# A change to a kernel

A Trainium2 kernel in raw Bass. Each change is traced through the code before it is run; then its result is given, and at the end why.

## The inputs

From the reference program:

~~~python
D_MODEL = 1024
BATCH = 1
SEQ = 1024
DEPTH = 1
DEC_BATCH = 8
DEC_SEQ = 8
PAST_LEN = 1024
PAGE_SIZE = 128
M_HEADS = 4
M_DK = 128
M_DV = 128
M_QK_WIDTH = M_HEADS * M_DK
M_WIDTH = M_HEADS * M_DV
MLSTM_CHUNK = 64
A_GROUPS = ((128, 1), (512, 4), (2048, 16))
A_HPG = 4
A_HD = 64
A_HEADS = len(A_GROUPS) * A_HPG
A_WIDTH = A_HEADS * A_HD
A_OUT_WIDTH = A_HPG * A_HD
A_BLOCK = 128
ROPE_THETA = 10000.0
D_FF = 2816
EPS = 1e-6
COL_SIZES = (M_QK_WIDTH, M_QK_WIDTH, M_WIDTH, M_HEADS, M_HEADS, M_WIDTH,
             A_WIDTH, A_WIDTH, A_WIDTH, D_MODEL, D_MODEL)
D_IN = sum(COL_SIZES)
kernel_name = "mlstm_dilated_swa_gated_macaron_step"
F32 = jnp.float32
_drawn_inputs = setup_inputs
def setup_inputs(seed: int = 0) -> dict:
    key = jax.random.key(seed)
    ks = jax.random.split(key, 32)
    def nrm(k, shape, scale):
        return jax.random.normal(k, shape, F32) * scale
    def gain(k, shape):
        return 1.0 + 0.02 * jax.random.normal(k, shape, F32)
    win_shape = lambda w: (DEPTH, DEC_BATCH, min(w, PAST_LEN), 2, A_HPG, A_HD)
    return {
        "x_prompt": nrm(ks[0], (BATCH, SEQ, D_MODEL), 1.0),
        "x_sample": nrm(ks[1], (DEC_BATCH, DEC_SEQ, D_MODEL), 1.0),
        "state_mlstm_C": nrm(ks[2], (DEPTH, DEC_BATCH, M_HEADS, M_DV, M_DK), 0.5),
        "state_mlstm_n": nrm(ks[3], (DEPTH, DEC_BATCH, M_HEADS, M_DK), 0.5),
        "state_mlstm_m": nrm(ks[4], (DEPTH, DEC_BATCH, M_HEADS), 1.0),
        "cache_win128_kv": nrm(ks[5], win_shape(A_GROUPS[0][0]), 1.0),
        "cache_win512_kv": nrm(ks[6], win_shape(A_GROUPS[1][0]), 1.0),
        "cache_win2048_kv": nrm(ks[7], win_shape(A_GROUPS[2][0]), 1.0),
        "g_ffn1": gain(ks[8], (DEPTH, D_MODEL)),
        "w1_gate": nrm(ks[9], (DEPTH, D_MODEL, D_FF), D_MODEL ** -0.5),
        "w1_up": nrm(ks[10], (DEPTH, D_MODEL, D_FF), D_MODEL ** -0.5),
        "w1_down": nrm(ks[11], (DEPTH, D_FF, D_MODEL), D_FF ** -0.5),
        "g_mix": gain(ks[12], (DEPTH, D_MODEL)),
        "w_in": nrm(ks[13], (DEPTH, D_MODEL, D_IN), D_MODEL ** -0.5),
        "b_igate": nrm(ks[14], (DEPTH, M_HEADS), 0.1),
        "b_fgate": 3.0 + 3.0 * jax.random.uniform(ks[15], (DEPTH, M_HEADS), F32),
        "g_mhead": gain(ks[16], (DEPTH, M_WIDTH)),
        "w_up_m": nrm(ks[17], (DEPTH, M_WIDTH, D_MODEL), M_WIDTH ** -0.5),
        "w_up_a": nrm(ks[18], (DEPTH, A_OUT_WIDTH, D_MODEL), A_OUT_WIDTH ** -0.5),
        "w_out": nrm(ks[19], (DEPTH, D_MODEL, D_MODEL), D_MODEL ** -0.5),
        "g_ffn2": gain(ks[20], (DEPTH, D_MODEL)),
        "w2_gate": nrm(ks[21], (DEPTH, D_MODEL, D_FF), D_MODEL ** -0.5),
        "w2_up": nrm(ks[22], (DEPTH, D_MODEL, D_FF), D_MODEL ** -0.5),
        "w2_down": nrm(ks[23], (DEPTH, D_FF, D_MODEL), D_FF ** -0.5),
        "g_final": gain(ks[24], (D_MODEL,)),
    }
def setup_inputs(seed=0):
    import zlib
    import numpy as np
    out = dict(_drawn_inputs(seed))
    spreads = {}
    factors = {'g_ffn1': 4.366,
     'g_mhead': 48.738,
     'g_ffn2': 7.614,
     'g_final': 8.134,
     'cache_win128_kv': 8.0,
     'cache_win512_kv': 8.0,
     'cache_win2048_kv': 8.0,
     'w_up_a': 4.216}
    for name, (base, spread) in spreads.items():
        noise = np.random.default_rng([zlib.crc32(name.encode()), seed]).standard_normal(out[name].shape)
        drawn = base * np.exp(spread * noise) if base else spread * noise
        out[name] = jnp.asarray(drawn.astype(out[name].dtype))
    for name, factor in factors.items():
        out[name] = (out[name] * factor).astype(out[name].dtype)
    return out
~~~

## The kernel

This version passes the check below. Parts that the changes do not touch are left out, as marked.

~~~python
from contextlib import ExitStack
import numpy as np
import concourse.bass as bass
from concourse import mybir
F32 = mybir.dt.float32
F32R = mybir.dt.float32r
BF16 = mybir.dt.bfloat16
ALU = mybir.AluOpType
ACT = mybir.ActivationFunctionType
AX = mybir.AxisListType
P = 128
D = 1024
KT = D // P
SEQ, NB, T = 1024, 8, 8
SAMP = NB * T
TOK = SEQ + SAMP
F = 2816
FFN_ITERS = F // (2 * P)
CHUNKS = ((0, 384), (384, 384), (768, TOK - 768))
NC = len(CHUNKS)
H = 4
DK = 128
HD = 64
G = 3
NBLK = SEQ // P
# ... lines 26 to 36 left out
PU_UP = PU_F + 20 * NC
PU_FFN2 = PU_UP + KT * NC
AU_IF = 24 * FFN_ITERS
AU_V = AU_IF + NC
AU_OUT = AU_V + 5 * 9
AU_FFN2 = AU_OUT + KT * NC
AU_END = AU_FFN2 + 24 * FFN_ITERS
def v_unit(s, t):
    return AU_IF + 9 * s + t + (NC if s else 0)
def sums_bank(h, c):
    return 0 if h < H - 1 else 4 + c
# ... lines 48 to 51 left out
C_ONES, C_ID, C_G, C_GM, C_EPS, C_ONE, C_BI, C_BF, C_MS, C_N = 0, 128, 256, 288, 292, 293, 294, 295, 296, 297
M_CAUSAL, M_SAMPLE, M_BLOCK, M_N = 0, 128, 192, 200
A_BAND, A_PAIR, A_ID, A_SAMP, A_N = 0, 256, 384, 512, 512 + 1176
SROW = H * T
KEYS_S = 128 + 512 + 512 + 24
SC_WIDTH = (152, 512, 512)
SC_KEY = (0, 152, 664)
# ... lines 59 to 64 left out
    return out
UNITS = attention_units()
NU = len(UNITS)
# ... lines 68 to 74 stand in the diff
    zqko = dram("zqko", (12, P, TOK))
    zgate = dram("zgate", (16, P, TOK))
    qr = dram("qr", (G, 2, P, TOK))
    x_kept = dram("x_kept", (P, KT, TOK))
    vm = dram("vm", (TOK, H, DK + 1))
# ... lines 80 to 83 left out
    o_att = dram("o_att", (SEQ, G, H, HD + 2))
    ctx = ExitStack()
    with ctx:
        at = [16512]
        def place(name, shape, dt=F32, offset=None):
            size = int(np.prod(shape[1:])) * (2 if dt == BF16 else 4)
            size = -(-size // 32) * 32
            o = at[0] if offset is None else offset
            t = nc.alloc_sbuf_tensor_at(name, shape, dt, offset=o)
            if offset is None:
                at[0] += size
            return t
        def overlay(base):
            o = [base]
            def put(name, shape, dt=F32):
                t = place(name, shape, dt, o[0])
                o[0] += -(-int(np.prod(shape[1:])) * (2 if dt == BF16 else 4) // 32) * 32
                assert o[0] <= 229344, (name, o[0])
# ... lines 102 to 107 stand in the diff
        con = place("con", [P, C_N])
        idb = place("idb", [P, P], BF16)
        MIX = at[0]
        h_hi = place("h_hi", [P, KT, TOK], F32R)
        h_lo = place("h_lo", [P, KT, TOK], F32R)
        ACTS = at[0]
        act_hi = place("act_hi", [P, 2, TOK], F32R)
        act_lo = place("act_lo", [P, 2, TOK], F32R)
        TEMP = at[0]
        put = overlay(TEMP)
# ... lines 118 to 120 left out
        put = overlay(TEMP)
        stage = put("stage", [P, 2, 2, 384])
        svm = put("svm", [P, 2, 2, DK + 1])
        sva = put("sva", [P, 2, H, HD + 1])
        at[0] = TEMP + 10496
        silu = place("silu", [P, 2, 384])
        zif_s = place("zif_s", [8, NC, 384], F32, TEMP)
        assert at[0] <= 229344
        at[0] = TEMP + 10496 + 3072
# ... lines 130 to 134 left out
        assert at[0] <= 229344
        put = overlay(ACTS)
        cost = put("cost", [P, TOK])
        sint = put("sint", [P, TOK])
        W32 = P + T
# ... lines 140 to 152 left out
        put = overlay(MIX)
        qT, kT, nM, nm, v1, Wd, qw, hn, oT, Cs = ([] for _ in range(10))
        for s in range(2):
# ... lines 156 to 160 left out
            Cs.append(put(f"Cs{s}", [P, NB, DK + 1]))
        ss = put("ss", [P, TOK])
        Cp = put("Cp", [P, 2, DK + 1])
        kw = put("kw", [P, 2, DK])
        Pm = put("Pm", [P, 2, P])
        vex = put("vex", [SAMP, NB, DK + 1])
# ... lines 167 to 171 left out
        put = overlay(16512)
        aqk = put("aqk", [HD, 2, 2, H, SEQ])
        aq, ak = aqk[:, :, 0], aqk[:, :, 1]
        av = put("av", [P, 2, NBLK, H * (HD + 1)])
# ... lines 176 to 179 left out
        put = overlay(MIX)
        kc = [put("kc0", [P, 2, 1152])]
        vc = [put("vc0", [P, 9, H * (HD + 1)])]
        sqs = put("sqs", [P, G, 2, SAMP])
        sks = put("sks", [P, G, 2, SAMP])
        vnw = put("vnw", [G * T, NB, H * (HD + 1)])
        smk = put("smk", [SROW, KEYS_S])
        soT = put("soT", [HD, H, NB, T])
        kc += [put(f"kc{i}", [P, 2, 1152]) for i in (1, 2)]
        vc += [put("vc1", [P, 9, H * (HD + 1)])]
        put = overlay(16512)
        spx = put("spx", [SROW, 2, KEYS_S])
        sqb = put("sqb", [P, G, 2, NB, SROW])
        spt = put("spt", [P, 10, SROW])
        smb = put("smb", [SROW, KEYS_S], BF16)
# ... lines 195 to 202 left out
        put = overlay(ACTS)
        mx_hi = [put("mx_hi0", [P, 6, 384], F32R)]
        mx_lo = [put("mx_lo0", [P, 6, 384], F32R)]
# ... lines 206 to 212 stand in the diff
        bank = lambda b, w: ps[:, b, 0:w]
        sem = lambda name: ctx.enter_context(nc.semaphore(name))
        acc_free = sem("acc_free")
# ... lines 216 to 221 left out
        att_in = [sem(f"att_in{i}") for i in range(2)]
# ... lines 223 to 243 left out
        head_in = [sem(f"head_in{i}") for i in range(2)]
        late_in = [sem(f"late_in{i}") for i in range(2)]
        x_saved = sem("x_saved")
# ... lines 247 to 252 stand in the diff
        hi_split = sem("hi_split")
        hm_out = sem("hm_out")
        hn_ready = sem("hn_ready")
# ... lines 256 to 285 left out
        rs_read = sem("rs_read")
        rs_ready = sem("rs_ready")
        rstd_ready = sem("rstd_ready")
        s_const = sem("s_const")
# ... lines 290 to 307 left out
        sqb_ready = sem("sqb_ready")
# ... lines 309 to 331 left out
        def _(sp):
# ... lines 333 to 349 left out
            for j in range(3):
                slab_behind(S_F + j, j)
                a, w = CHUNKS[j]
                sp.dma_start(x_kept[:, :, a:a + w], x[:, :, a:a + w]).then_inc(x_saved, 16)
# ... lines 354 to 358 left out
            def load_keys(g):
                s = g % 2
                for half in range(2):
                    for dst, src in ((aq, qr), (ak, kr_out)):
                        sp.dma_start(dst[32 * half:32 * half + 32, s],
                                     src[g, half, :, 0:SEQ].rearrange("(h p) t -> p h t", h=H)).then_inc(att_in[s], 16)
# ... lines 365 to 376 left out
            sp.dma_start(gcol[0:SAMP, 8, :], rows[2, :, SEQ:TOK].rearrange("h p -> p h"), allow_slow_non_contiguous=True).then_inc(mix_const, 16)
            def load_head(h):
                s = h % 2
                for dst, src in ((nM[s][:], rows[0, h].unsqueeze(0).to_broadcast([P, TOK])),
                                 (kT[s][:], zqko[4 + h]), (qT[s][:], zqko[h]),
                                 (nm[s][:], rows[1, h].unsqueeze(0).to_broadcast([P, TOK])),
                                 (v1[s][:, 0:8], vm[0:SEQ, h].rearrange("(n p) e -> p n e", p=P)),
                                 (v1[s][0:SAMP, 8], vm[SEQ:TOK, h])):
# ... lines 385 to 387 left out
                for dst, src in ((Cs[s][:], state_in[h]), (oT[s][:], zqko[8 + h])):
                    sp.dma_start(dst, src).then_inc(late_in[s], 16)
# ... lines 390 to 402 stand in the diff
            load_keys(1)
            load_values(1)
            load_head(1)
            load_late(1)
            last_of = [max(u for u, x_ in enumerate(UNITS) if x_[0] == g) for g in range(G)]
            def store_outputs(u):
                g, blk, h0, nh, nk = UNITS[u]
                sp.wait_ge(o_ready, u + 1)
                o = o_att[:, g, h0:h0 + nh, :]
                src = ao[:, u % 2, 0:nh]
                if g == 0:
                    sp.dma_start(o[blk * P:(blk + 1) * P], src).then_inc(o_stored[u % 2], 16)
                elif g == 1:
                    r, qb = blk // 2, blk % 2
                    o = o.rearrange("(q p r) h e -> r q p h e", p=P, r=4)
                    sp.dma_start(o[r, qb], src).then_inc(o_stored[u % 2], 16)
                else:
                    sp.dma_start(o.rearrange("(i u) h e -> u i h e", u=8)[blk], src).then_inc(o_stored[u % 2], 16)
                if u == last_of[0]:
                    load_keys(2)
                    load_values(2)
# ... lines 424 to 431 left out
            def load_sample():
                load_keys_s(0)
                for half in range(2):
                    for r in range(2):
                        for dst, src in ((sqs, qr), (sks, kr_out)):
                            for g in range(G):
                                sp.dma_start(dst[64 * r + 32 * half:64 * r + 32 * half + 32, g],
                                             src[g, half, :, SEQ:TOK].rearrange("(p r d) t -> r d p t", p=2, r=2)[r]).then_inc(s_const, 16)
# ... lines 440 to 445 stand in the diff
                    sp.wait_ge(cp_ready, 8 * h)
                    sp.dma_start(c_out[h - 1], Cp[:, 0]).then_inc(cp_out, 16)
                    sp.wait_ge(hn_ready, 9 * h)
                    sp.wait_ge(cs_ready, 8 * h)
                    sp.dma_start(cs_out[h - 1], Cs[(h - 1) % 2][:]).then_inc(cs_outd, 16)
                    if h + 1 < H:
# ... lines 452 to 460 stand in the diff
                        sp.wait_ge(cs_outd, 16 * h)
                        load_late(h + 1)
                    else:
                        sp.wait_ge(cs_outd, 16 * h)
                        sp.dma_start(smk[:], amasks[0:SROW, A_SAMP:A_N]).then_inc(s_const, 16)
# ... lines 466 to 470 left out
            sp.dma_start(mix[H - 1], ss[:]).then_inc(hm_out, 16)
# ... lines 472 to 474 left out
            for s in range(2):
                sp.wait_ge(o_stored[s], 16 * len(UNITS[s::2]))
# ... lines 477 to 505 left out
            for h in range(H):
                sp.dma_start(mix[4 + h // 2, 64 * (h % 2):64 * (h % 2) + 64, SEQ:TOK],
# ... lines 508 to 511 left out
            for c in range(NC):
                a, w = CHUNKS[c]
                for d in range(KT):
                    n = KT * c + d
                    if n >= 2:
                        sp.wait_ge(sg_read, n - 1)
                    sp.dma_start(sgate[:, n % 2, :, 0:w],
# ... lines 519 to 528 stand in the diff
                for j in range(3):
                    slab_behind(3 * i + j, j)
            for c in range(NC):
                a, w = CHUNKS[c]
                for k in range(KT):
                    q = KT * c + k
# ... lines 535 to 550 left out
        def _(pe):
# ... lines 552 to 560 left out
            def norm_sums(n, c):
# ... lines 562 to 564 left out
                for k in range(KT):
                    q = 24 * n + 8 * c + k
                    pe.wait_ge(sq_ready, q + 1)
                    pe.matmul(bank(SUM_BANK[c], w), ones, sq[:, q % 2, 0:w], start=(k == 0), stop=(k == KT - 1)).then_inc(sq_free, 1)
# ... lines 569 to 571 left out
            def pair_unit(j, c, unit, par):
                a, w = CHUNKS[c]
                pe.wait_ge(pair_free, unit + 1)
                for half, full in ((0, gate_full), (1, up_full)):
                    products(bank(2 * par + half, w), lambda k: (
                        whi[:, j, (8 * half + k) * P:(8 * half + k + 1) * P],
                        wlo[:, j, (8 * half + k) * P:(8 * half + k + 1) * P],
                        h_hi[:, k, a:a + w], h_lo[:, k, a:a + w]), KT).then_inc(full, 1)
# ... lines 580 to 613 left out
            for s in range(5):
                j = (S_V + s) % 3
                pe.wait_ge(slab_ready, S_V + s + 1)
                for t in range(9):
# ... lines 618 to 622 left out
                    products(bank(4 + v % 4, 256), lambda k: (h_hi[:, k, a:a + P], h_lo[:, k, a:a + P],
                                                              whi[:, j, k * 256:(k + 1) * 256],
                                                              wlo[:, j, k * 256:(k + 1) * 256]), KT).then_inc(acc_full, 1)
# ... lines 626 to 629 left out
                if s == 0:
                    for c, (a, w) in enumerate(CHUNKS):
                        v = if_unit(c)
                        pe.wait_ge(acc_free, v + 1)
                        products(bank(4 + v % 4, w), lambda k: (
                            whi[:, S_IF % 3, k * 256:k * 256 + P], wlo[:, S_IF % 3, k * 256:k * 256 + P],
                            h_hi[:, k, a:a + w], h_lo[:, k, a:a + w]), KT).then_inc(acc_full, 1)
# ... lines 637 to 656 left out
            def scores(w):
                h, c, n, tok = where(w)
                s = h % 2
                if c == 0:
                    pe.wait_ge(head_in[s], HEAD_IN * (h // 2 + 1))
                if w == 0:
                    pe.wait_ge(pair_free, PU_UP + 2)
                    pe.wait_ge(acc_free, 4 + AU_OUT)
                else:
                    pe.wait_ge(kw_ready, w)
                    pe.wait_ge(pm_ready, w)
                if h > 0 and 3 <= c <= 5:
                    pe.wait_ge(rs_read, 3 * (h - 1) + c - 2)
                pe.transpose(ps[0:n, 0, 0:P], kT[s][:, tok], ident)
                pe.matmul(ps[0:n, 1, 0:n], kT[s][:, tok], qT[s][:, tok], start=True, stop=True).then_inc(ts_full, 1)
# ... lines 672 to 700 left out
            def states(w):
# ... lines 702 to 704 left out
                if c < 8:
# ... lines 706 to 708 left out
                    pe.matmul(ps[:, 3, 0:DK + 1], kw[:, w % 2, :], v1[s][:, c, :], start=True, stop=True).then_inc(cu_full, 1)
                else:
                    pe.wait_ge(cp_ready, 8 * h + 8)
                    for q in range(NB):
# ... lines 713 to 716 left out
                        pe.matmul(ps[:, 3 - q % 2, 0:DK + 1], kw[0:SAMP, w % 2, :], vex[:, q, :],
                                  start=True, stop=True).then_inc(su_full, 1)
            def norm_head(h, c):
# ... lines 720 to 723 left out
                else:
                    pe.wait_ge(p_ready, NU)
                    pe.wait_ge(pt_ready, NU)
                pe.matmul(bank(sums_bank(h, c), w), ones, ss[:, a:a + w], start=True, stop=True).then_inc(ss_full, 1)
# ... lines 728 to 734 left out
            def att_scores(u):
                g, blk, h0, nh, nk = UNITS[u]
                s = g % 2
                if u == 0:
                    pe.wait_ge(amb_ready, 1)
                if u == 0 or UNITS[u - 1][0] != g:
                    pe.wait_ge(att_in[s], ATT_IN[g])
                if u >= 2:
                    pe.wait_ge(p_ready, u - 1)
                b = 4 + u % 2
                mask = (amb[:, 256:384] if g == 2 else amb[:, 256 - 128 * nk:256])
                pe.matmul(ps[:, b, :], idb[:], mask.unsqueeze(1).to_broadcast([P, nh, nk * P]), start=True, stop=False)
                for i in range(nh):
                    q = tokens(aq[:, s, h0 + i, :], g, blk)
                    k = tokens(ak[:, s, h0 + i, :], g, blk - (nk - 1), nk)
                    mm = pe.matmul(ps[:, b, i * nk * P:(i + 1) * nk * P], q, k, start=False, stop=(i == nh - 1))
                mm.then_inc(as_full, 1)
            def att_turn(u):
                pe.wait_ge(p_ready, u + 1)
                if u >= 1:
                    pe.wait_ge(pt_ready, u)
                for i in range(4):
                    mm = pe.transpose(ps[:, 6, i * P:(i + 1) * P], ap_[:, u % 2, i * P:(i + 1) * P], ident)
                mm.then_inc(pt_full, 1)
            def att_values(u):
                g, blk, h0, nh, nk = UNITS[u]
# ... lines 761 to 766 stand in the diff
                        mm = pe.matmul(ps[:, 7, i * (HD + 1):(i + 1) * (HD + 1)],
# ... lines 768 to 791 stand in the diff
                norm_head(H - 1, c)
            def s_scores(b):
                if b == 0:
                    pe.wait_ge(sqb_ready, 1)
                    pe.wait_ge(o_ready, NU)
# ... lines 797 to 800 left out
                pe.wait_ge(s_const, S_CONST)
                pe.wait_ge(s_in[b % 3], 16 * (b // 3 + 1))
                for i, wd in enumerate(SC_WIDTH):
                    pe.matmul(ps[0:SROW, i, 0:wd], idb[0:SROW, 0:SROW], smb[:, SC_KEY[i]:SC_KEY[i] + wd], start=True, stop=False)
                for p in range(2):
                    last = p == 1
                    pe.matmul(ps[0:SROW, 0, 0:128], sqb[:, 0, p, b, :], kc[b % 3][:, p, 0:128], start=False, stop=False)
                    for g in range(G):
                        pe.matmul(ps[0:SROW, 0, 128 + T * g:128 + T * g + T], sqb[:, g, p, b, :],
                                  sks[:, g, p, T * b:T * b + T], start=False, stop=(last and g == G - 1))
                    pe.matmul(ps[0:SROW, 1, :], sqb[:, 1, p, b, :], kc[b % 3][:, p, 128:640], start=False, stop=last)
                    mm = pe.matmul(ps[0:SROW, 2, :], sqb[:, 2, p, b, :], kc[b % 3][:, p, 640:1152], start=False, stop=last)
                mm.then_inc(ss2_full, 1)
            def s_turn(b):
# ... lines 815 to 820 left out
                pe.transpose(ps[0:G * T, 3, 9 * SROW:10 * SROW], spx[:, b % 2, 128:152], ident[0:SROW, 0:SROW]).then_inc(st_full, 1)
            def s_values(b):
                if b == 0:
                    pe.wait_ge(rs_read, 3 * H)
# ... lines 825 to 830 left out
                pe.matmul(ps[0:SROW, 4, 0:H * (HD + 1)], spt[0:G * T, 9, :], vnw[:, b, :], start=False, stop=True).then_inc(sv_full, 1)
            def s_out_turn(b):
# ... lines 833 to 835 left out
                for h in range(H):
                    mm = pe.matmul(ps[0:HD, 5, T * h:T * h + T], so[:, b % 2, h, :], ident[0:SROW, T * h:T * h + T], start=True, stop=True)
# ... lines 838 to 873 left out
            for s in range(4):
                j = (S_OUT + s) % 3
                pe.wait_ge(slab_ready, S_OUT + s + 1)
                for c, (a, w) in enumerate(CHUNKS):
                    pe.wait_ge(pair_free, PU_UP + KT * (c + 1) + 2)
                    for dd in range(2):
                        v = AU_OUT + 6 * s + 2 * c + dd
                        pe.wait_ge(acc_free, v + 1)
                        products(bank(4 + v % 4, w), lambda k: (
                            whi[:, j, k * 256 + dd * P:k * 256 + (dd + 1) * P], wlo[:, j, k * 256 + dd * P:k * 256 + (dd + 1) * P],
                            h_hi[:, k, a:a + w], h_lo[:, k, a:a + w]), KT).then_inc(acc_full, 1)
# ... lines 885 to 891 left out
        def _(act):
            eps = con[:, C_EPS:C_EPS + 1]
            def norm(n, x_done):
                def squares(c):
# ... lines 896 to 905 left out
                    act.activation(rstd[:, c % 2, 0:w], bank(SUM_BANK[c], w), ACT.Sqrt, bias=eps, scale=1.0 / D).then_inc(std_ready, 1)
                def highs(c):
                    a, w = CHUNKS[c]
                    for k in range(KT):
                        q = 24 * n + 8 * c + k
                        act.wait_ge(ht_ready, q + 1)
                        act.activation(h_hi[:, k, a:a + w], htmp[:, q % 2, 0:w], ACT.Copy).then_inc(hhi_ready, 1)
# ... lines 913 to 924 left out
            def ffn(n):
                pu, fu = (0, 0) if n == 0 else (PU_FFN2, 6 * FFN_ITERS)
                with act.Fori(0, FFN_ITERS) as i:
                    for j in range(2):
                        for c, (a, w) in enumerate(CHUNKS):
# ... lines 930 to 932 left out
                            act.activation(silu[:, par, 0:w], bank(2 * par, w), ACT.Silu).then_inc(silu_done, 1)
                            act.wait_ge(mul_done, 6 * i + (fu + k + 1))
                            act.activation(act_hi[:, j, a:a + w], bank(2 * par + 1, w), ACT.Copy).then_inc(acthi_done, 1)
# ... lines 936 to 947 left out
            for s in range(5):
                for t in range(9):
# ... lines 950 to 954 left out
                    else:
                        act.dma_start(va_out[tok, s - 2, :], sva[rws, n % 2].rearrange("p h e -> p (h e)")).then_inc(v_stored[n % 2], 16)
                if s == 0:
# ... lines 958 to 961 left out
                    for dst, h0 in ((zi, 0), (zf, H)):
                        for h in range(H):
                            r = slice(8 * h, 8 * h + 8)
                            act.dma_start(dst[r, 0:P], zif[h0 + h, 0:SEQ].rearrange("(c t) -> c t", t=P)).then_inc(gates_in, 16)
                            act.dma_start(dst[r, P:W32], zif[h0 + h, SEQ:TOK].rearrange("(b t) -> b t", t=T)).then_inc(gates_in, 16)
            def store(u, dst):
                act.dma_start(dst, stage[:, u % 2, :, 0:dst.shape[-1]]).then_inc(stored[u % 2], 16)
            def plain(u, kind, pair, c):
# ... lines 970 to 973 left out
                for half, full in ((0, gate_full), (1, up_full)):
                    act.wait_ge(full, PU_F + u + 1)
                    ins = act.activation(stage[:, par, half, 0:w], bank(2 * par + half, w),
                                         ACT.Sigmoid if kind == 2 else ACT.Copy, scale=DK ** -0.5 if kind == 1 else 1.0)
                ins.then_inc(pair_free, 1)
# ... lines 979 to 986 left out
            act.activation(gl[:], ge[:], ACT.Ln, bias=con[0:32, C_ONE:C_ONE + 1]).then_inc(gl_ready, 1)
# ... lines 988 to 1002 left out
            def gate_unit(i, j, c):
# ... lines 1004 to 1007 left out
                for half, full in ((0, gate_full), (1, up_full)):
                    act.wait_ge(full, 6 * i + (PU_F + 36 + k + 1))
                    ins = act.activation(stage[:, par, half, 0:w], bank(2 * par + half, w), ACT.Sigmoid)
                ins.then_inc(pair_free, 1)
# ... lines 1012 to 1025 left out
            for n, t in enumerate((ge, gl, gna)):
                for h in range(H):
                    r = slice(8 * h, 8 * h + 8)
                    act.dma_start(rows[n, h, 0:SEQ].rearrange("(c t) -> c t", t=P), t[r, 0:P]).then_inc(grows_out, 16)
                    act.dma_start(rows[n, h, SEQ:TOK].rearrange("(b t) -> b t", t=T), t[r, P:W32]).then_inc(grows_out, 16)
            act.dma_start(ms_out, gmn[:, P + T - 1:P + T]).then_inc(ms_stored, 16)
            gate_unit(0, 1, 1)
            gate_unit(0, 1, 2)
            with act.Fori(1, 4) as i:
                for j in range(2):
                    for c in range(NC):
                        gate_unit(i, j, c)
            def exps(h):
                s = h % 2
                act.wait_ge(arg_ready, h + 1)
                act.activation(ecol[:, s], ecol[:, s], ACT.Exp)
                act.activation(Wd[s][:, 0:SEQ], Wd[s][:, 0:SEQ], ACT.Exp)
                act.activation(Wd[s][0:SAMP, SEQ:TOK], Wd[s][0:SAMP, SEQ:TOK], ACT.Exp).then_inc(wd_ready, 1)
                if h > 0:
                    late_exps(h)
            def late_exps(h):
                s = h % 2
                act.activation(nm[s][:], nm[s][:], ACT.Exp)
                act.activation(wsc[:, s, 1:2], wsc[:, s, 1:2], ACT.Exp)
                act.activation(qw[s][:], qw[s][:], ACT.Exp).then_inc(exp_ready, 1)
            def keys(w):
                h, c = divmod(w, 9)
                act.wait_ge(ts_full, w + 1)
                if c == 0:
                    act.wait_ge(wd_ready, h + 1)
                if w >= 2:
                    act.wait_ge(cu_full, 8 * ((w - 2) // 9) + min((w - 2) % 9 + 1, 8))
                    act.wait_ge(su_full, 8 * ((w - 1) // 9))
                if c < 8:
                    act.activation(kw[:, w % 2, :], ps[:, 0, 0:P], ACT.Copy,
                                   scale=ecol[:, h % 2, 2, c:c + 1]).then_inc(kw_ready, 1)
                else:
                    act.activation(kw[0:SAMP, w % 2, :], ps[0:SAMP, 0, 0:P], ACT.Copy).then_inc(kw_ready, 1)
            def head_squares(h):
                act.wait_ge(hn_ready, 9 * (h + 1))
                if h > 0:
                    act.wait_ge(hm_out, 16 * h)
                act.activation(ss[:], hn[h % 2][:], ACT.Square).then_inc(sqh_ready, 1)
# ... lines 1069 to 1077 stand in the diff
                act.wait_ge(mx_full, u + 1)
                if u >= 2:
                    act.wait_ge(pt_full, u - 1)
                wd = nk * P
                for i in range(nh):
                    ins = act.activation(ap_[:, u % 2, i * wd:(i + 1) * wd], ps[:, 4 + u % 2, i * wd:(i + 1) * wd], ACT.Exp,
                                         bias=amx[:, u % 4, i:i + 1])
                ins.then_inc(p_ready, 1)
            def att_copy(u):
                act.wait_ge(pt_full, u + 1)
# ... lines 1088 to 1105 stand in the diff
                    head_scale(h - 1, c - 1)
                if c == 6 and h + 1 < H:
                    exps(h + 1)
            head_squares(H - 1)
            for c in range(NC):
                head_scale(H - 1, c)
            def branch_high(c, k):
# ... lines 1113 to 1115 left out
                act.activation(mx_hi[c % 2][:, k, 0:w], mxin[:, n % 4, 0:w], ACT.Copy).then_inc(mx_hid, 1)
            for b in range(NB):
# ... lines 1118 to 1120 left out
                for i, wd in enumerate(SC_WIDTH):
                    ins = act.activation(spx[:, b % 2, SC_KEY[i]:SC_KEY[i] + wd], ps[0:SROW, i, 0:wd], ACT.Exp,
                                         bias=smx[:, b % 2, 3:4])
                ins.then_inc(sp_ready, 1)
# ... lines 1125 to 1131 left out
            for c, (a, w) in enumerate(CHUNKS):
                for d in range(KT):
                    n = KT * c + d
                    act.wait_ge(mg_ready, n + 1)
                    act.activation(h_hi[:, d, a:a + w], bank(2 * (d % 2) + 1, w), ACT.Copy).then_inc(mg_hid, 1)
                    if c + 1 < NC and d >= 2:
# ... lines 1138 to 1143 left out
        def _(dve):
            steps = [0]
            def link(ins):
                steps[0] += 1
                ins.then_inc(dve_step, 1)
                dve.wait_ge(dve_step, steps[0])
# ... lines 1150 to 1154 left out
            def norm(n, x_done):
                gains = con[:, C_G + 8 * n:C_G + 8 * n + 8]
                def scaled(c, k):
# ... lines 1158 to 1169 left out
                    ins = dve.scalar_tensor_tensor(htmp[:, q % 2, 0:w], x[:, k, a:a + w], gains[:, k:k + 1],
                                                   rstd[:, c % 2, 0:w], ALU.mult, ALU.mult)
                    ins.then_inc(ht_ready if n < 3 else y_ready, 1)
# ... lines 1173 to 1277 left out
            for j in range(6):
                for c, (a, w) in enumerate(CHUNKS):
                    u = 18 + 3 * j + c
                    par = u % 2
                    scale = HD ** -0.5 if j < 3 else 1.0
# ... lines 1283 to 1295 left out
            for c in range(NBLK):
                link(dve.tensor_tensor(mtmp[:, c, :], mrow[:, :, c], lr[:, 1, :, c], ALU.max))
                ins = dve.tensor_tensor(mrow[:, :, c + 1], mtmp[:, c, :], lr[:, 0, :, c], ALU.add)
# ... lines 1299 to 1330 left out
            def sample_parts(h):
# ... lines 1332 to 1338 left out
                for b in range(NB):
                    ins = dve.tensor_scalar(vex[:, b, :], v1[s][0:SAMP, 8, :], own[:, s, b:b + 1], None, ALU.mult)
                ins.then_inc(samp_ready, 1)
# ... lines 1342 to 1351 left out
            def new_state(w):
# ... lines 1353 to 1362 left out
                if c == 0:
                    dve.tensor_copy(dst, ps[:, 3, 0:DK + 1]).then_inc(cp_ready, 1)
                else:
                    dve.scalar_tensor_tensor(dst, Cp[:, c % 2], ecol[:, h % 2, 0, c:c + 1], ps[:, 3, 0:DK + 1],
                                             ALU.mult, ALU.add).then_inc(cp_ready, 1)
            def sample_states(h):
                for b in range(NB):
                    n = 8 * h + b
                    dve.wait_ge(su_full, n + 1)
                    dve.scalar_tensor_tensor(Cs[h % 2][:, b], Cs[h % 2][:, b], ecol[:, h % 2, 1, b:b + 1],
                                             ps[:, 3 - b % 2, 0:DK + 1], ALU.mult, ALU.add).then_inc(cs_ready, 1)
            def hidden(w):
# ... lines 1375 to 1377 left out
                tok = slice(c * P, c * P + n)
# ... lines 1379 to 1381 left out
                link(dve.scalar_tensor_tensor(den[:, 0:n], ps[:, b, P:P + n], -1.0, nm[h % 2][:, tok], ALU.mult, ALU.max))
                link(dve.tensor_tensor(den[:, 0:n], ps[:, b, P:P + n], den[:, 0:n], ALU.max))
                link(dve.reciprocal(den[:, 0:n], den[:, 0:n]))
                dve.tensor_tensor(hn[h % 2][:, tok], ps[:, b, 0:n], den[:, 0:n], ALU.mult).then_inc(hn_ready, 1)
            def finish(h):
                dve.wait_ge(rs_ready, h + 1)
                link(dve.scalar_tensor_tensor(ss[:], hn[h % 2][:], con[:, C_GM + h:C_GM + h + 1], ss[:], ALU.mult, ALU.mult))
                dve.tensor_tensor(ss[:], ss[:], oT[h % 2][:], ALU.mult).then_inc(head_done, 1)
            def att_max(u):
                nh = UNITS[u][3]
                dve.wait_ge(as_full, u + 1)
                if u >= 4:
                    dve.wait_ge(o_ready, u - 3)
                dve.tensor_reduce(amx[:, u % 4, 0:nh], ps[:, 4 + u % 2, :].rearrange("p (h k) -> p h k", h=nh), AX.X, ALU.max,
                                  negate=True).then_inc(mx_full, 1)
            def att_out(u):
                nh = UNITS[u][3]
                dve.wait_ge(ov_full, u + 1)
                if u >= 2:
# ... lines 1401 to 1406 stand in the diff
            dve.wait_ge(gcol_ready, 1)
# ... lines 1408 to 1424 stand in the diff
                if c == 7:
                    sample_parts(h)
                if c == 8:
# ... lines 1428 to 1448 stand in the diff
                dve.wait_ge(ss2_full, b + 1)
                for i, wd in enumerate(SC_WIDTH):
                    last = dve.tensor_reduce(smx[:, s, i:i + 1], ps[0:SROW, i, 0:wd], AX.X, ALU.max)
                link(last)
                dve.tensor_reduce(smx[:, s, 3:4], smx[:, s, 0:3], AX.X, ALU.max, negate=True).then_inc(smx_ready, 1)
            def s_turned(b):
# ... lines 1455 to 1458 left out
                dve.tensor_copy(spt[0:G * T, 9, :], ps[0:G * T, 3, 9 * SROW:10 * SROW]).then_inc(spt_ready, 1)
            def s_outputs(b):
                dve.wait_ge(sv_full, b + 1)
                link(dve.reciprocal(smx[:, b % 2, 0:1], ps[0:SROW, 4, HD:HD + 1]))
# ... lines 1463 to 1467 left out
            def group_weights(n):
# ... lines 1469 to 1473 left out
                link(dve.tensor_tensor(ocm[:, s], nmax[:, 0], nmax[:, 1], ALU.min))
                link(dve.tensor_tensor(ocm[:, s], ocm[:, s], nmax[:, 2], ALU.min))
                dve.tensor_tensor(ocw[:, s], ocm[:, s].unsqueeze(1).to_broadcast([P, G, H]), nmax,
                                  ALU.subtract).then_inc(ocw_ready, 1)
            def combine(n):
# ... lines 1479 to 1483 left out
                link(last)
                link(dve.tensor_tensor(oacc[:, s], oc[:, s, 0, :, 0:HD + 1], oc[:, s, 1, :, 0:HD + 1], ALU.add))
                dve.tensor_tensor(oacc[:, s], oacc[:, s], oc[:, s, 2, :, 0:HD + 1], ALU.add).then_inc(oc_read, 1)
                dve.wait_ge(oc_read, n + 1)
                link(dve.reciprocal(ocm[:, s], oacc[:, s, :, HD]))
# ... lines 1489 to 1539 left out
            for s in range(4):
                dve.wait_ge(x_back2 if s else x_back, 16)
                for c, (a, w) in enumerate(CHUNKS):
                    for dd in range(2):
# ... lines 1544 to 1546 left out
                        dve.tensor_tensor(x[:, d, a:a + w], bank(4 + v % 4, w), x[:, d, a:a + w], ALU.add).then_inc(acc_free, 1)
# ... lines 1548 to 1578 left out
def kernel(x_prompt, x_sample, state_mlstm_C, state_mlstm_n, state_mlstm_m,
# ... lines 1580 to 1641 left out
    ins = dict(stream=stream, xT=xT, cols=cols, masks=masks, amasks=am, cos_t=cos_t, sin_t=sin_t,
# ... lines 1643 to 1646 left out
    ins = {k: np.ascontiguousarray(v) for k, v in ins.items()}
# ... lines 1648 to 1663 left out
~~~

## The check

Each version is built for the chip and then run in the instruction-level simulator with its race detector on. The run must end, and the outputs must be finite and agree with the reference within bounds. A version can fail by a data race, a semaphore race, a deadlock, NaN or inf, wrong values, a read of memory that it has not written, or a refusal by the build. The simulator fills memory that was never written with NaN and refuses most reads of bytes that still belong to an earlier tile. The race detector takes semaphore waits and drains, with what follows from them, as order. Queue order serves between TensorE's matmuls and transposes, except in the row-tile case below; on another engine it does not order a compute instruction's write after an earlier compute instruction's read, whatever the distance. It also counts as data races, when nothing orders them, two engines on one PSUM bank and 32-partition quadrant, reads included; two matmuls from different row tiles of one tiling mode into one bank and quadrant; and two Pool instructions in which different Q7 cores both read or both write the same 16 partitions, the cores being counted from each operand's start partition. A wait on an engine's compute instruction covers its earlier compute instructions. Most reads of SBUF or PSUM bytes last written under another tensor's name are refused, padding included.

## Change 1, to the kernel above

~~~diff
--- before.py
+++ after.py
@@ -68,7 +68,9 @@
 HEAD_IN = 16 * 6
 LATE_IN = 16 * 2
 S_CONST = 16 * (1 + 9 * G)
-ATT_IN = (16 * 5, 16 * 8, 16 * (5 + 5))
+ATT_IN = (16 * 4, 16 * 4, 16 * 8)
+AV_IN = (16, 16 * 4, 16 * 2)
+LEAD = 3
 def program(nc, stream, xT, cols, masks, amasks, cos_t, sin_t, state_in, m_in, kc_in, vc_in,
             y_out, c_out, m_out, cs_out, ms_out, kr_out, va_out):
     dram = lambda name, shape: nc.dram_tensor(name, shape, F32).ap()
@@ -102,6 +104,7 @@
                 return t
             return put
         x = place("x", [P, KT, TOK])
+        RAW = at[0]
         raw = place("raw", [P, 3, SLAB])
         whi = place("whi", [P, 3, SLAB], F32R)
         wlo = place("wlo", [P, 3, SLAB], F32R)
@@ -206,7 +209,7 @@
         mxin = put("mxin", [P, 4, 384])
         sgate = put("sgate", [P, 2, 2, 384])
         mgt = put("mgt", [P, 384])
-        put = overlay(16512)
+        put = overlay(RAW - 2 * 6 * 384 * 4)
         mx_hi.append(put("mx_hi1", [P, 6, 384], F32R))
         mx_lo.append(put("mx_lo1", [P, 6, 384], F32R))
         ps = nc.alloc_psum_tensor("ps", [P, 8, 512], F32)
@@ -247,6 +250,8 @@
         gt_full = sem("gt_full")
         gcol_ready = sem("gcol_ready")
         wd_ready = sem("wd_ready")
+        ln_ready = sem("ln_ready")
+        av_in = [sem(f"av_in{i}") for i in range(2)]
         x_back = sem("x_back")
         x_back2 = sem("x_back2")
         hhi_ready = sem("hhi_ready")
@@ -390,13 +395,13 @@
             def load_values(g):
                 s = g % 2
                 if g == 0:
-                    sp.dma_start(av[:, s], va_out[0:SEQ, g].rearrange("(n p) e -> p n e", p=P)).then_inc(att_in[s], 16)
+                    sp.dma_start(av[:, s], va_out[0:SEQ, g].rearrange("(n p) e -> p n e", p=P)).then_inc(av_in[s], 16)
                 elif g == 1:
                     v = va_out[0:SEQ, g].rearrange("(q p r) e -> r p q e", p=P, r=4)
                     for r in range(4):
-                        sp.dma_start(av[:, s, 2 * r:2 * r + 2], v[r]).then_inc(att_in[s], 16)
+                        sp.dma_start(av[:, s, 2 * r:2 * r + 2], v[r]).then_inc(av_in[s], 16)
                 else:
-                    sp.dma_start(av[:, s], va_out[0:SEQ, g].rearrange("(i u) e -> i u e", u=8)).then_inc(att_in[s], 16)
+                    sp.dma_start(av[:, s], va_out[0:SEQ, g].rearrange("(i u) e -> i u e", u=8)).then_inc(av_in[s], 16)
             load_head(0)
             load_values(0)
             load_late(0)
@@ -440,6 +445,8 @@
                 for g in range(G):
                     sp.dma_start(vnw[T * g:T * g + T], va_out[SEQ:TOK, g].rearrange("(b t) e -> t b e", t=T)).then_inc(s_const, 16)
                 load_values_s(0)
+            for u in range(LEAD):
+                store_outputs(u)
             for w in range(9 * H):
                 h, c = divmod(w, 9)
                 if h > 0 and c == 0:
@@ -452,9 +459,9 @@
                         load_head(h + 1)
                     else:
                         load_sample()
-                if w < NU:
-                    store_outputs(w)
-                if h > 0 and c == 6:
+                if w + LEAD < NU:
+                    store_outputs(w + LEAD)
+                if h > 0 and c == 5:
                     sp.wait_ge(head_done, h)
                     sp.dma_start(mix[h - 1], ss[:]).then_inc(hm_out, 16)
                     if h + 1 < H:
@@ -519,10 +526,11 @@
                                  zgate.rearrange("(j d) p t -> d p j t", j=2)[d, :, :, a:a + w]).then_inc(sg_in[n % 2], 16)
                     if c + 1 < NC and d >= 2:
                         load_branch(c + 1, d - 2)
-                    if n == KT * 2 + 2:
+                    if n == 2:
+                        sp.dma_start(x[:, 0:3], x_kept[:, 0:3]).then_inc(x_back, 16)
+                    if n == KT * NC - 1:
                         sp.wait_ge(up_full, PU_UP + KT * 2)
-                        sp.dma_start(x[:, 0:2], x_kept[:, 0:2]).then_inc(x_back, 16)
-                        sp.dma_start(x[:, 2:KT], x_kept[:, 2:KT]).then_inc(x_back2, 16)
+                        sp.dma_start(x[:, 3:KT], x_kept[:, 3:KT]).then_inc(x_back2, 16)
             for s in range(S_UP + 6, 3 * (-(-(S_UP + 6) // 3))):
                 slab_behind(s, s % 3)
             with sp.Fori(-(-(S_UP + 6) // 3), SLABS // 3) as i:
@@ -761,6 +769,8 @@
                 pe.wait_ge(pt_ready, u + 1)
                 if u >= 1:
                     pe.wait_ge(o_ready, u)
+                if u == 0 or UNITS[u - 1][0] != g:
+                    pe.wait_ge(av_in[g % 2], AV_IN[g])
                 for i in range(nh):
                     for k in range(nk):
                         hh = (h0 + i) * (HD + 1)
@@ -768,24 +778,30 @@
                                        apt[:, u % 2, (i * nk + k) * P:(i * nk + k + 1) * P],
                                        av[:, g % 2, blk - (nk - 1) + k, hh:hh + HD + 1], start=(k == 0), stop=(k == nk - 1))
                 mm.then_inc(ov_full, 1)
-            scores(0)
             att_scores(0)
+            for u in range(LEAD):
+                att_scores(u + 1)
+                att_turn(u)
+                if u == 0:
+                    scores(0)
+                att_values(u)
             for w in range(9 * H):
                 h, c = divmod(w, 9)
+                u = w + LEAD
                 if w + 1 < 9 * H:
                     scores(w + 1)
-                if w + 1 < NU:
-                    att_scores(w + 1)
-                if w < NU:
-                    att_turn(w)
+                if u + 1 < NU:
+                    att_scores(u + 1)
+                if u < NU:
+                    att_turn(u)
                 if c < 8:
                     states(w)
                     outputs(w)
                 else:
                     outputs(w)
                     states(w)
-                if w < NU:
-                    att_values(w)
+                if u < NU:
+                    att_values(u)
                 if h > 0 and 1 <= c <= 3:
                     norm_head(h - 1, c - 1)
             for c in range(NC):
@@ -1069,9 +1085,11 @@
             def head_scale(h, c):
                 a, w = CHUNKS[c]
                 act.wait_ge(ss_full, 3 * h + c + 1)
-                act.activation(ss[:, a:a + w], bank(sums_bank(h, c), w), ACT.Ln, bias=eps, scale=1.0 / DK).then_inc(rs_read, 1)
+                act.activation(ss[:, a:a + w], bank(sums_bank(h, c), w), ACT.Copy).then_inc(rs_read, 1)
                 if c == 2:
                     act.wait_ge(rs_read, 3 * h + 3)
+                    act.activation(ss[:], ss[:], ACT.Ln, bias=eps, scale=1.0 / DK).then_inc(ln_ready, 1)
+                    act.wait_ge(ln_ready, h + 1)
                     act.activation(ss[:], ss[:], ACT.Exp, scale=-0.5).then_inc(rs_ready, 1)
             def att_exps(u):
                 g, blk, h0, nh, nk = UNITS[u]
@@ -1088,18 +1106,23 @@
                 if u >= 2:
                     act.wait_ge(ov_full, u - 1)
                 act.activation(apt[:, u % 2, :], ps[:, 6, :], ACT.Copy).then_inc(pt_ready, 1)
-            exps(0)
-            keys(0)
             att_exps(0)
-            late_exps(0)
+            for u in range(LEAD):
+                att_copy(u)
+                att_exps(u + 1)
+                if u == 0:
+                    exps(0)
+                    keys(0)
+                    late_exps(0)
             for w in range(9 * H):
                 h, c = divmod(w, 9)
                 if w + 1 < 9 * H:
                     keys(w + 1)
-                if w < NU:
-                    att_copy(w)
-                if w + 1 < NU:
-                    att_exps(w + 1)
+                u = w + LEAD
+                if u < NU:
+                    att_copy(u)
+                if u + 1 < NU:
+                    att_exps(u + 1)
                 if h > 0 and c == 0:
                     head_squares(h - 1)
                 if h > 0 and 1 <= c <= 3:
@@ -1401,6 +1424,16 @@
                     dve.wait_ge(o_stored[u % 2], 16 * (u // 2))
                 dve.tensor_copy(ao[:, u % 2, 0:nh, 0:HD + 1], ps[:, 7, 0:nh * (HD + 1)].rearrange("p (h e) -> p h e", h=nh))
                 dve.tensor_copy(ao[:, u % 2, 0:nh, HD + 1], amx[:, u % 4, 0:nh]).then_inc(o_ready, 1)
+            def sample_queries():
+                dve.wait_ge(s_const, S_CONST)
+                dve.tensor_copy(smb[:], smk[:])
+                link(dve.memset(sqb[:], 0.0))
+                for r in range(2):
+                    for p in range(2):
+                        h, rw = 2 * p + r, slice(64 * r, 64 * r + 64)
+                        ins = dve.tensor_copy(sqb[rw, :, p, :, T * h:T * h + T],
+                                              sqs[rw, :, p, :].rearrange("d g (b t) -> d g b t", t=T))
+                ins.then_inc(sqb_ready, 1)
             dve.wait_ge(gt_full, 1)
             dve.tensor_copy(gcol[:, 0:8, :].rearrange("p c h -> p h c"),
                             ps[:, 4, 0:32].rearrange("p (h c) -> p h c", h=H)).then_inc(gcol_ready, 1)
@@ -1408,17 +1441,23 @@
             dve.wait_ge(att_const, 16)
             dve.wait_ge(idb_ready, 1)
             dve.tensor_copy(amb[:], amf[:]).then_inc(amb_ready, 1)
+            att_max(0)
+            att_max(1)
             dve.wait_ge(mix_const, 16 * 4)
             args(0)
-            att_max(0)
+            for u in range(LEAD):
+                att_out(u)
+                if u + 2 <= LEAD:
+                    att_max(u + 2)
             weights(0)
             queries(0)
             for w in range(9 * H):
                 h, c = divmod(w, 9)
                 if w + 1 < 9 * H:
                     weights(w + 1)
-                if w + 1 < NU:
-                    att_max(w + 1)
+                u = w + LEAD
+                if u + 1 < NU:
+                    att_max(u + 1)
                 if c < 8:
                     new_state(w)
                 hidden(w)
@@ -1428,21 +1467,14 @@
                     sample_states(h)
                     if h + 1 < H:
                         queries(h + 1)
-                if w < NU:
-                    att_out(w)
+                if u < NU:
+                    att_out(u)
                 if c == 4 and h > 0:
                     finish(h - 1)
                 if c == 5 and h + 1 < H:
                     args(h + 1)
-            dve.wait_ge(s_const, S_CONST)
-            dve.tensor_copy(smb[:], smk[:])
-            link(dve.memset(sqb[:], 0.0))
-            for r in range(2):
-                for p in range(2):
-                    h, rw = 2 * p + r, slice(64 * r, 64 * r + 64)
-                    ins = dve.tensor_copy(sqb[rw, :, p, :, T * h:T * h + T],
-                                          sqs[rw, :, p, :].rearrange("d g (b t) -> d g b t", t=T))
-            ins.then_inc(sqb_ready, 1)
+                if w == 9 * H - 2:
+                    sample_queries()
             finish(H - 1)
             def s_max(b):
                 s = b % 2
~~~

### Trace

1. Hunks in order.
- Constants: `ATT_IN` drops the value loads, `AV_IN` is new, `LEAD = 3`.
- SBUF: `RAW` is recorded; `mx_hi1`/`mx_lo1` move from 16512 to `RAW - 18432`.
- Semaphores `ln_ready` and `av_in[2]`; `load_values` increments `av_in`.
- SP: three early `store_outputs`, then `w + LEAD`; the mix store moves from `c == 6` to `c == 5`; `x_back` (rows 0:3) at `n == 2`, `x_back2` (rows 3:8) at `n == 23`.
- PE: an `av_in` wait; `att_scores(0)` before `scores(0)`; attention leads by 3.
- ACT: `head_scale` copies, then one Ln and one Exp over `ss`; attention leads by 3.
- DVE: `sample_queries` moves to `w == 34`; attention leads by 3.

2. Counts. `load_keys` issues 2 halves x 2 = 4 DMAs, or 64. Group 0 waits `att_in[0]` 64, group 1 `att_in[1]` 64, group 2 `att_in[0]` 128. Values: group 0 gives 16 on `av_in[0]`, group 1 gives 64 on `av_in[1]`, group 2 brings `av_in[0]` to 32. These are `AV_IN`. Each wait takes the full total, and group 2's loads are issued only after `store_outputs(last_of[0])` has waited for `o_ready`, so no later increment can stand in for an earlier one. The counts agree.

3. Does the moved `mx_hi1` meet `x` rows 0:3? `x` is 8*1088*4 = 34816 bytes from 16512, so `RAW` = 51328. The pair takes 2*9216 = 18432, so 32896 to 51328. Rows 0:3 end at 16512+13056 = 29568. They are disjoint, and the pair stops exactly at `raw`. Row 3 runs to 33920 and is overlapped, but it belongs to `x_back2`. That load waits `up_full >= PU_UP + 16`, meaning that merge chunks 0 and 1 are finished; chunk 2 uses `mx_hi[0]`. Consumer: `s == 0` handles d = 0, 1 after `x_back`; `s >= 1` handles d = 2 upwards after `x_back2`. Row 2 came with the earlier load. All rows are rewritten under the name `x` before DVE reads them.

4. Is the load at `n == 2` too early for what lives at 16512? Through 29568 the sample phase has `spx` (9408 bytes, to 25920) and part of `sqb` (to 32064). SP has passed `wait_ge(sg_read, 1)`, which belongs to the first merge product; the merge matmuls stand after all sample matmuls and transposes on PE. The increment's line is left out, as are the overlay's buffers past `smb` (35696) that `mx_hi1` now covers. The sample and combine code is printed before the merge, and branch 1 is split only at merge trip d >= 2. No printed line leaves a reader alive there.

5. PE now reaches bank 4 before `scores(0)`, which holds `wait_ge(acc_free, 4 + AU_OUT)`. Can `att_scores(0)` write bank 4, or `att_scores(1)` bank 5 and `att_turn(0)` bank 6, while an old accumulator is being read? `att_scores(0)` waits `amb_ready`, which DVE increments after its earlier work, including the `gcol` copy out of bank 4. A wait on an engine's compute instruction covers its earlier compute instructions. An accumulator drained by ACT would precede its later `gate_unit` releases of `pair_free`, which PE waits for in `pair_unit`. Bank 7 is first written in `att_values(0)`, after `scores(0)`. The Trainium skill's PSUM page makes bank sharing between engines an error; here the order exists through `amb_ready`.

6. First trips, for deadlock. PE: scores 0, scores 1, turn 0, `scores(0)`, values 0. DVE: max 0, max 1, `args(0)`, out 0, max 2, out 1, max 3, out 2. ACT: exps 0, copy 0, exps 1, then `exps(0)`, `keys(0)`, `late_exps(0)`.
- `exps(0)` waits `arg_ready` 1; `args(0)` needs nothing of ACT's later work.
- `keys(0)` needs `ts_full` 1 from `scores(0)`, which only needs turn 0 (`p_ready` 1) before it.
- Values 0 needs `pt_ready` 1, already given before `exps(0)`.
- `att_scores(2)` needs `p_ready` 1; max 2 follows; `att_exps(2)` needs `mx_full` 3 and `pt_full` 1.
- Out 2 needs `o_stored[0]` 16; SP stores 0 to 2 before its loop.
`amx` has four slots: max 3 uses slot 3, and max 4 waits `o_ready` 1.

7. Middle and end. The units number 15 + 12 + 8 = 35 by the 512-column score width, against 36 steps. At w = 9 SP waits `cp_ready` 8, `hn_ready` 9 and `cs_ready` 8 before `store_outputs(12)`; DVE gave all three by w = 8, where `att_out(11)` needs unit 9, stored at SP w = 6. At c = 5 SP first stores unit w+3, then waits `head_done`, which `finish` gives at c = 4. `att_out` in DVE's next two steps needs units already stored by then. Unit 34 falls at w = 31, and the guard `u < NU` ends it. No cycle appears.

8. `load_late` one step sooner: it overwrites `oT` and `Cs` of head h-1. `head_done` covers the `oT` read and `cs_outd` the `Cs` store. Closed.

9. `head_scale`: a Copy replaces one chunk of `ss` after its matmul (`ss_full`); the whole-row Ln follows `rs_read` 3h+3, so all three reads and writes are done; Exp follows `ln_ready` h+1. The value is still (mean + eps)^(-1/2). `finish` waits `rs_ready`. Bank 0 is released after the Copy that reads it. Correct.

10. `sample_queries` at w = 34 writes `sqb` (25920 to 32064) and `smb` (33344 to 35696), inside slot 0 of `aqk` (16512 to 49280), which group 2 uses. Is PE still reading it? The last `att_scores`, unit 34, runs at PE step w = 30; DVE passed `ov_full` 35 in `att_out(34)` at w = 31, covering it.
Does it hang on `s_const` 448? 24 query/key loads, 3 `vnw` and 1 `smk` make 28*16. `smk` is issued at SP w = 32 after `head_done` 3, given at DVE w = 31, and `cs_outd` 48, fed by a store that needs `cs_ready` 24. No need for DVE w = 35. The `memset` is linked before the copies, and `sqb_ready` covers the `smb` copy too.

11. Group 2 loads into slot 0 follow unit 14's `o_ready` at SP w = 11; its first scores, unit 27, come at PE w = 23 behind `att_in[0]` 128, and its values behind `av_in[0]` 32. Group 1's reads stay in slot 1.

12. No fault follows from the printed lines. The riskiest accesses are the early bank 4 to 6 writes, closed by `amb_ready` with DVE's program order, and the `x` reload at `n == 2`, which leans on a partly unprinted `sg_read` chain. The forecast is a pass.

Verdict before the run: it passes the check (chance of passing: 85 in 100).

### Result

The version passed the check.

## Why change 1 passed

A near version deadlocked:

~~~text
DeadlockException: Deadlock detected!
simulate(): machine quiescent with 8 timeline(s) still parked — deadlock:
  Core 0: PE waits for ACT, ACT waits for PE.
  The program has branches, so an instruction said to be still to come may never run.
  Core 0: PE is stuck at I-4395 (EventSemaphore, just before kernel.py:777): pt_ready (Sem179) is 1 and must be >= 2. ACT I-9002 (Activation, kernel.py:1107) would add 1, but comes 5 instructions after I-8996, where ACT is stuck; 33 more instructions would add to it.
[cut]
~~~

From that version to this one:

~~~diff
--- before.py
+++ after.py
@@ -783,6 +783,7 @@
                 att_scores(u + 1)
                 att_turn(u)
+                if u == 0:
+                    scores(0)
                 att_values(u)
-            scores(0)
             for w in range(9 * H):
                 h, c = divmod(w, 9)
~~~

The near version broke in the new prologue, where PE and ACT each mix attention work with the first head's work.

On ACT, `exps(0)`, `keys(0)` and `late_exps(0)` stand at `u == 0`, ahead of `att_copy(1)`. `keys(0)` waits `act.wait_ge(ts_full, w + 1)`, that is 1, and only PE's `scores(0)` raises it. On PE, `att_values(1)` waits `pe.wait_ge(pt_ready, u + 1)`, that is 2, and `att_copy(1)` gives the second increment.

So `scores(0)` must come before `att_values(1)` on PE. The lines `if u == 0:` and `scores(0)`, placed before `att_values(u)`, ensure it.

The near version issued `scores(0)` after the whole `LEAD` loop. Its message has PE stuck with `pt_ready` at 1, needing 2, while the ACT increment I-9002 stands behind I-8996, where ACT is stuck. The part of the message shown does not name ACT's wait, only that ACT waits for PE; by the code it is `ts_full` in `keys(0)`, the one wait between `att_copy(0)` and `att_copy(1)` whose increment PE still holds behind `att_values(1)`. The printed 1, the named increment and "33 more" total 35, the trace's unit count.

The rule comes from the code and the message: each queue stops at an unmet wait, so two queues must not each hold the other's increment behind one.

The trace in hindsight. Step 6 decided it: it walked the PE, DVE and ACT prologues and noted that `keys(0)` "needs `ts_full` 1 from `scores(0)`" with only turn 0 before it. The near version's deadlock turns on that order. Step 4 rested on left-out lines for the `sg_read` increment and the overlay past `smb`, and step 5 on left-out readers of the accumulator banks. Step 7's 15 + 12 + 8 units also come from a list not printed, though the message's count fits 35. The pass settles these doubts for the simulator's check; chip behaviour is not run.

To carry over. When a prologue runs one pipeline ahead of another on several in-order queues, list each queue's waits in issue order and check that the instruction raising each semaphore does not stand behind a wait that depends on it.
